# A change to a kernel

A Trainium2 kernel in raw Bass. Each change is traced through the code before it is run; then its result is given, and at the end why.

## The inputs

From the reference program:

~~~python
D_MODEL = 2048
BATCH = 1
SEQ = 256
DEPTH = 1
DEC_BATCH = 8
DEC_SEQ = 8
PAST_LEN = 2048
PAGE_SIZE = 128
HG_HEADS = 8
HG_DK = 128
HG_DV = 128
HG_WIDTH = HG_HEADS * HG_DV
HG_CHUNK = 64
DA_HEADS = 8
DA_DH = 64
DA_DV = 2 * DA_DH
DA_WIDTH = DA_HEADS * DA_DV
N_BUCKETS = 32
REL_MAX_DISTANCE = 128
Q_BLOCK = 128
D_FF = ((8 * D_MODEL // 3 + 255) // 256) * 256
RMS_EPS = 1e-6
NEG_INF = -1e30
_IN_SIZES = (HG_HEADS * HG_DK, HG_HEADS * HG_DK, HG_WIDTH, HG_WIDTH,
             2 * DA_HEADS * DA_DH, 2 * DA_HEADS * DA_DH, DA_WIDTH, D_MODEL, D_MODEL)
IN_SPLIT_POINTS = tuple(int(s) for s in np.cumsum(_IN_SIZES)[:-1])
N_IN = int(sum(_IN_SIZES))
kernel_name = 'hgrn2_diffattn_gated_hybrid_step'
_drawn_inputs = setup_inputs
def setup_inputs(seed: int = 0) -> dict:
    key = jax.random.key(seed)
    ks = jax.random.split(key, 26)
    n_pages = PAST_LEN // PAGE_SIZE
    n_used = DEC_BATCH * n_pages
    n_pool = n_used + max(1, n_used // 4)
    f32 = jnp.float32
    def nrm(k, shape, scale):
        return jax.random.normal(k, shape, f32) * scale
    def gain(k, shape):
        return 1.0 + 0.02 * jax.random.normal(k, shape, f32)
    page_table = jax.random.permutation(ks[5], n_pool)[:n_used].reshape(DEC_BATCH, n_pages).astype(jnp.int32)
    return {
        'x_prompt': nrm(ks[0], (BATCH, SEQ, D_MODEL), 1.0),
        'x_sample': nrm(ks[1], (DEC_BATCH, DEC_SEQ, D_MODEL), 1.0),
        'cache_k': nrm(ks[2], (DEPTH, n_pool, PAGE_SIZE, 2 * DA_HEADS, DA_DH), 1.0),
        'cache_v': nrm(ks[3], (DEPTH, n_pool, PAGE_SIZE, DA_HEADS, DA_DV), 1.0),
        'state_hgrn': nrm(ks[4], (DEPTH, DEC_BATCH, HG_HEADS, HG_DK, HG_DV), 0.5),
        'page_table': page_table,
        'norm_mix_pre': gain(ks[6], (DEPTH, D_MODEL)),
        'norm_mix_post': gain(ks[7], (DEPTH, D_MODEL)),
        'norm_ffn_pre': gain(ks[8], (DEPTH, D_MODEL)),
        'norm_ffn_post': gain(ks[9], (DEPTH, D_MODEL)),
        'w_in': nrm(ks[10], (DEPTH, D_MODEL, N_IN), D_MODEL ** -0.5),
        'hg_lb_logits': nrm(ks[11], (DEPTH + 1, HG_HEADS * HG_DK), 0.1),
        'hg_norm_w': gain(ks[12], (DEPTH, HG_DV)),
        'da_lambda_q1': nrm(ks[13], (DEPTH, DA_DH), 0.1),
        'da_lambda_k1': nrm(ks[14], (DEPTH, DA_DH), 0.1),
        'da_lambda_q2': nrm(ks[15], (DEPTH, DA_DH), 0.1),
        'da_lambda_k2': nrm(ks[16], (DEPTH, DA_DH), 0.1),
        'da_subln_w': gain(ks[17], (DEPTH, DA_DV)),
        'rel_bias_table': nrm(ks[18], (N_BUCKETS, 2 * DA_HEADS), 0.5),
        'w_branch_hg': nrm(ks[19], (DEPTH, HG_WIDTH, D_MODEL), HG_WIDTH ** -0.5),
        'w_branch_da': nrm(ks[20], (DEPTH, DA_WIDTH, D_MODEL), DA_WIDTH ** -0.5),
        'w_out': nrm(ks[21], (DEPTH, D_MODEL, D_MODEL), D_MODEL ** -0.5),
        'w_ffn_up': nrm(ks[22], (DEPTH, D_MODEL, 2 * D_FF), D_MODEL ** -0.5),
        'w_ffn_down': nrm(ks[23], (DEPTH, D_FF, D_MODEL), D_FF ** -0.5),
    }
def setup_inputs(seed=0):
    import zlib
    import numpy as np
    out = dict(_drawn_inputs(seed))
    spreads = {}
    factors = {'norm_mix_post': 3.429,
     'norm_ffn_pre': 3.44,
     'norm_ffn_post': 4.814,
     'hg_norm_w': 6.201,
     'da_subln_w': 4.38}
    for name, (base, spread) in spreads.items():
        noise = np.random.default_rng([zlib.crc32(name.encode()), seed]).standard_normal(out[name].shape)
        drawn = base * np.exp(spread * noise) if base else spread * noise
        out[name] = jnp.asarray(drawn.astype(out[name].dtype))
    for name, factor in factors.items():
        out[name] = (out[name] * factor).astype(out[name].dtype)
    return out
~~~

## The kernel

This version passes the check below. Parts that the changes do not touch are left out, as marked.

~~~python
from contextlib import ExitStack
import concourse.bass as bass
from concourse import mybir
ALU = mybir.AluOpType
ACT = mybir.ActivationFunctionType
AX_X = mybir.AxisListType.X
F32 = mybir.dt.float32
F32R = mybir.dt.float32r
I32 = mybir.dt.int32
P = 128
D_MODEL, D_FF = 2048, 5632
SEQ, NB, NQ = 256, 8, 8
T = SEQ + NB * NQ
# ... lines 14 to 26 left out
NEAR = P + NQ
# ... lines 28 to 63 left out
class Steps:
    def __init__(self, sem, names, lead=0):
        self.sem, self.names, self.lead, self.next = sem, names.split(), lead, 0
    def at(self, rnd, name):
        return len(self.names) * (rnd + self.lead) + self.names.index(name) + 1
    def begin(self):
        self.next = 0
    def done(self, ins, name):
        assert self.names[self.next] == name, (self.names[self.next], name)
        self.next += 1
        ins.then_inc(self.sem, 1)
    def last(self, rnd):
        return self.at(rnd, self.names[-1])
def build(nc, xT, ck, cv, st, pt, w_in, w_hg, w_da, w_out, w_up, w_dn, nrm, hgw, lbl, lamv,
          table, c_ident, c_scan, c_causal, c_own, c_hot, c_coef,
          y_T, k_T, v_T, h_p, h_s):
    with ExitStack() as ctx:
        def sb(name, shape, dt=F32, where=None):
            return (where or ctx).enter_context(nc.sbuf_tensor(name, shape, dt))
        def sem(name):
            return ctx.enter_context(nc.semaphore(name))
# ... lines 85 to 101 left out
        stage = [sb(f"stage{j}", [P, 4, T]) for j in range(2)]
# ... lines 103 to 109 left out
        scan_keep = sb("scan_keep", [P, T], F32, at_in)
        rs_all = sb("rs_all", [P, T], F32, at_in)
        causal = sb("causal", [CHUNK, CHUNKS, CHUNK], I32, at_in)
        own = sb("own", [CHUNK, NB], F32, at_in)
        lb_t = sb("lb_t", [P, 8, HEADS], F32, at_in)
        lb, omlb = lb_t[:, 6, :], lb_t[:, 7, :]
        aT = sb("aT", [CHUNK, CHUNKS, CHUNK], F32, at_in)
        at_x = ExitStack()
        x_sq = [sb(f"x_sq{j}", [P, 2, T], F32, at_x) for j in range(3)]
        x_raw = sb("x_raw", [P, KT, T], F32, at_x)
        v_all = sb("v_all", [NB * NQ, HEADS * DV], F32, at_x)
        x_sum = sb("x_sum", [P, T], F32, at_x)
        lam_in = sb("lam_in", [P, 4, DH], F32, at_x)
        lam_p = sb("lam_p", [P, 2, DH], F32, at_x)
        hot = sb("hot", [33, BIAS_L], F32, at_x)
        tab = sb("tab", [33, MAPS], F32, at_x)
        bias_vec = sb("bias_vec", [MAPS, BIAS_L], F32, at_x)
        at_x.close()
        at_r = ExitStack()
        mq, mk, mv = (sb(n, [P, T], F32, at_r) for n in ("mq", "mk", "mv"))
        s0 = sb("s0", [P, NB, DV], F32, at_r)
        mb = sb("mb", [P, 2, 2 * P], F32, at_r)
        q_rows = sb("q_rows", [P, HEADS, 32], F32, at_r)
        q_all = sb("q_all", [P, HEADS, NB * NQ], F32, at_r)
        k_all = sb("k_all", [P, HEADS, NB * NQ], F32, at_r)
        k_own = sb("k_own", [P, HEADS, NQ], F32, at_r)
        p_new = sb("p_new", [NQ, P], F32, at_r)
        near = sb("near", [P, NEAR], F32, at_r)
        far = sb("far", [P, 2], F32, at_r)
        mxk = sb("mxk", [P, 6], F32, at_r)
        l_all = sb("l_all", [P, 2], F32, at_r)
        w_row = sb("w_row", [P, 1], F32, at_r)
        mx = sb("mx", [P, 4], F32, at_r)
        nmx = sb("nmx", [P, 4], F32, at_r)
        sm = sb("sm", [P, 4], F32, at_r)
# ... lines 145 to 150 stand in the diff
        lg = fg
        G = sb("G", [P, T], F32, at_h)
        eG = sb("eG", [P, T], F32, at_h)
        kg = sb("kg", [P, T], F32, at_h)
        kd = fg
        qg = sb("qg", [P, T], F32, at_h)
        v_tok = sb("v_tok", [P, 2, P], F32, at_h)
        i_tok = sb("i_tok", [CHUNK, CHUNKS, DV], F32, at_h)
        kd_tok = sb("kd_tok", [CHUNK, CHUNKS, P], F32, at_h)
        i_own = sb("i_own", [CHUNK, NB // 2, DV], F32, at_h)
        s_at = sb("s_at", [P, 2, 3 * P], F32, at_h)
        pd2 = sb("pd2", [P, 3 * P], F32, at_h)
        pd = sb("pd", [P, 3 * P], F32, at_h)
        pdt = pd2.rearrange("p (c k) -> p c k", c=3)
        at_h.close()
        at_mix = ExitStack()
        p_keys = sb("p_keys", [P, PAGES, P], F32, at_mix)
        v_new = sb("v_new", [NQ, HEADS * DV], F32, at_mix)
        o_rows = sb("o_rows", [P, 2 * DV], F32, at_mix)
# ... lines 170 to 176 stand in the diff
        at_ring.close()
        sb("raw_kept", [P, RAW, 1024])
        at_branch = ExitStack()
        sb("below_branch", [P, 4, T], F32, at_branch)
        br = {b: [sb(f"br_{part}{b}", [P, HEADS, T], F32R, at_branch) for part in ("hi", "lo")] for b in (1, 0)}
        br_hi, br_lo = ([br[b][part] for b in range(2)] for part in range(2))
        m_hi = sb("m_hi", [P, KT, T], F32R, at_branch)
        m_lo = sb("m_lo", [P, KT, T], F32R, at_branch)
        gates = sb("gates", [P, 2, 4, T], F32, at_branch)
        at_branch.close()
        at_end = ExitStack()
        sb("below_end", [P, 4, T], F32, at_end)
        ffn = sb("ffn", [P, KT, T], F32, at_end)
        at_end.close()
        sq_sum, sq_part, rs_mix, rs_ffn = (sb(n, [P, T]) for n in ("sq_sum", "sq_part", "rs_mix", "rs_ffn"))
        h2_hi = sb("h2_hi", [P, KT, T], F32R)
        h2_lo = sb("h2_lo", [P, KT, T], F32R)
        at_out = ExitStack()
        sb("below_mixed", [P, 2 * KT, T], F32, at_out)
        mixed = sb("mixed", [P, KT, T], F32, at_out)
        at_out.close()
        hidden = sb("hidden", [P, FT_N, T])
        hid_hi = [sb(f"hid_hi{j}", [P, T], F32R) for j in range(HALVES)]
        hid_lo = [sb(f"hid_lo{j}", [P, T], F32R) for j in range(HALVES)]
        raw_landed = [sem(f"raw_landed{j}") for j in range(RING)]
        hi_ready = sem("hi_ready")
        lo_ready = sem("lo_ready")
        granule_used = sem("granule_used")
        set_done = sem("set_done")
        set_out = sem("set_out")
        stage_free = sem("stage_free")
        u_stored = sem("u_stored")
        const_landed = sem("const_landed")
        const_ready = sem("const_ready")
        x_landed = [sem(f"x_landed{q}") for q in range(8)]
        gain_landed = sem("gain_landed")
        u_pe = Steps(sem("u_pe"), "bias ss")
        u_act = Steps(sem("u_act"), "h0 s0 h1 s1 h2 s2 h3 s3 lb_e lam_e h4 s4 h5 s5 h6 s6 h7 s7 root")
        u_vec = Steps(sem("u_vec"), "ones tab l0 l1 a1 l2 a2 lb_max lb_d lam_p lam_d l3 a3 l4 a4 l5 a5 lb_s lb_r lb omlb aT lam1"
                      " lam2 neg cf l6 a6 l7 a7 sum bias_vec rs")
        copied = sem("copied")
        bias_stored = sem("bias_stored")
        new_v_turned, new_v_kept, new_v_stored = sem("new_v_turned"), sem("new_v_kept"), sem("new_v_stored")
        head_landed = sem("head_landed")
        HEAD_LOADS = 16 * 6
        h_pe = Steps(sem("h_pe"), "scores vk i_t kd_t a ds pd_t pv ds_s0 o ds_s1", 1)
        h_act = Steps(sem("h_act"), "ef tok lg eG p i_tok kd_tok pdt o_att", 1)
        h_vec = Steps(sem("h_vec"), "fg kin s max nmax G Gd qkd rc rcl pd2 pd own0 aT st1 st2 st3 st4 own1 s_new0 o s_new1", 1)
        passed = sem("passed")
        h_pool = Steps(sem("h_pool"), "stored", 1)
        head_stored = sem("head_stored")
        page_used = sem("page_used")
# ... lines 229 to 236 stand in the diff
        q_zero = sem("q_zero")
        d_pe = Steps(sem("d_pe"), "ss")
        d_act = Steps(sem("d_act"), "hh sq rt dh")
        d_vec = Steps(sem("d_vec"), "hl r n dl")
        b_act = Steps(sem("b_act"), "e hi")
        b_vec = Steps(sem("b_vec"), "yh yd sum lo")
        gates_landed, x_back = sem("gates_landed"), sem("x_back")
        m_act = Steps(sem("m_act"), "c0 c1 c2 c3 sq")
        m_vec = Steps(sem("m_vec"), "part sum", 1)
        e_pe = Steps(sem("e_pe"), "ss")
        e_act = Steps(sem("e_act"), "rt h0 sq0 h1 sq1 h2 sq2 h3 sq3 rt2")
        e_vec = Steps(sem("e_vec"), "rs n0 x0 l0 n1 x1 l1 n2 x2 l2 n3 x3 l3 rs2")
        e_pe2 = Steps(sem("e_pe2"), "p0 p1 p2 p3")
        f_act = Steps(sem("f_act"), "e")
        f_vec = Steps(sem("f_vec"), "g gs u act")
        down_done = sem("down_done")
        g_act = Steps(sem("g_act"), "c0 c1 c2 c3 c4 c5 c6 c7 q0 q1")
        g_vec = Steps(sem("g_vec"), "p0 s0 p1 s1")
        y_pe = Steps(sem("y_pe"), "ss")
        y_act = Steps(sem("y_act"), "rt")
        y_vec = Steps(sem("y_vec"), "rs n0 y0 n1 y1 n2 y2 n3 y3")
        sums_zero = sem("sums_zero")
        y_stored = sem("y_stored")
        block = ctx.enter_context(nc.Block())
        def w_granule(w, q, n):
            return w.rearrange("s q p n -> q s p n")[q][bass.ds(n, 1)].rearrange("a p n -> (a p) n")
        def load(sp, r, slot, src, first=False):
            if not first:
                sp.wait_ge(lo_ready, r - RAW + 1)
            sp.dma_start(raw[slot][:, :], src).then_inc(raw_landed[slot], 16)
        def split_hi(act, r, slot, use, first=False):
            act.wait_ge(raw_landed[slot], 16 * (use + MORE[slot]))
            if not first:
                act.wait_ge(granule_used, r - HALVES + 1)
            act.activation(w_hi[slot % HALVES][:, :], raw[slot][:, :], ACT.Copy).then_inc(hi_ready, 1)
# ... lines 272 to 331 left out
        def read_set(dve, s, to, stored):
            dve.wait_ge(stage_free, stored)
            for m in range(4):
                bank_ready(dve, s, m, 8 * s + 8)
                dve.tensor_tensor(stage[to][:, m, :], ps[:, m, 0:T], rs_all[:, :], ALU.mult).then_inc(set_out, 1)
        def hg_set(h):
            return FIRST - 1 + 2 * h
        def gate_set(g):
            return FIRST + 2 * g
        def act_head(act, q, h):
            x = stage[0]
            if q == 1:
                h_act.begin()
                act.wait_ge(set_out, 4 * hg_set(h) + 2)
# ... lines 346 to 353 left out
            if q == 3:
# ... lines 355 to 359 left out
                for m in range(2):
                    for b, (c0, c1) in enumerate(((0, P), (P, 3 * P))):
                        k = 2 * m + b
                        ins = act.activation(s_at[:, m, c0:c1], s_at[:, m, c0:c1], ACT.Exp,
                                             bias=nmx[:, k:k + 1], accum_out=sm[:, k:k + 1])
# ... lines 365 to 381 left out
        def vec_head(dve, q, h):
            def chain(ins, name):
                h_vec.done(ins, name)
                dve.wait_ge(h_vec.sem, h_vec.at(h, name))
            x = stage[0]
            if q == 1:
                h_vec.begin()
                dve.wait_ge(h_act.sem, h_act.at(h, "ef"))
                chain(dve.tensor_scalar(fg[:, :], kin[:, :], omlb[:, bass.ds(h, 1)], lb[:, bass.ds(h, 1)],
                                        ALU.mult, ALU.add), "fg")
                h_vec.done(dve.tensor_scalar(kin[:, :], fg[:, :], -1.0, 1.0, ALU.mult, ALU.add), "kin")
                dve.wait_ge(h_pe.sem, h_pe.at(h, "scores"))
                for m in range(2):
                    close = mb[:, m, :]
                    dve.scalar_tensor_tensor(s_at[:, m, 0:P], ps[:, 4 + m, 0:P], SCALE, close[:, P:2 * P],
                                             ALU.mult, ALU.add)
                    ins = dve.scalar_tensor_tensor(s_at[:, m, P:3 * P], ps[:, 4 + m, P:3 * P], SCALE, close,
                                             ALU.mult, ALU.add)
                chain(ins, "s")
                for m in range(2):
                    dve.tensor_reduce(mx[:, 2 * m:2 * m + 1], s_at[:, m, 0:P], AX_X, ALU.max)
                    ins = dve.tensor_reduce(mx[:, 2 * m + 1:2 * m + 2], s_at[:, m, P:3 * P], AX_X, ALU.max)
                chain(ins, "max")
                h_vec.done(dve.tensor_scalar(nmx[:, :], mx[:, :], -1.0, None, ALU.mult), "nmax")
            if q == 2:
                dve.wait_ge(h_act.sem, h_act.at(h, "lg"))
                chain(dve.tensor_tensor_scan(G[:, :], scan_keep[:, :], lg[:, :], 0.0, ALU.mult, ALU.add), "G")
# ... lines 409 to 413 left out
            if q == 4:
                dve.wait_ge(h_act.sem, h_act.at(h, "eG"))
                dve.tensor_tensor(qg[:, :], x[:, 0, :], eG[:, :], ALU.mult)
                dve.tensor_tensor(kg[:, :], kg[:, :], kin[:, :], ALU.mult)
                h_vec.done(dve.tensor_tensor(kd[:, :], kd[:, :], kin[:, :], ALU.mult), "qkd")
            if q == 4:
                dve.wait_ge(h_act.sem, h_act.at(h, "p"))
                chain(dve.reciprocal(rc[:, :], sm[:, :]), "rc")
                chain(dve.tensor_scalar(rc[:, 2:4], rc[:, 2:4], neg_lam[:, 0:1], None, ALU.mult), "rcl")
                spans = ((0, P), (P, 3 * P))
                for b, (c0, c1) in enumerate(spans):
                    ins = dve.tensor_scalar(pd2[:, c0:c1], s_at[:, 1, c0:c1], rc[:, 2 + b:3 + b], None, ALU.mult)
                chain(ins, "pd2")
                for b, (c0, c1) in enumerate(spans):
                    ins = dve.scalar_tensor_tensor(pd[:, c0:c1], s_at[:, 0, c0:c1], rc[:, b:b + 1],
                                                   pd2[:, c0:c1], ALU.mult, ALU.add)
                h_vec.done(ins, "pd")
            def own_part(b):
                return dve.tensor_tensor(
                    i_own[:, :, :], i_tok[:, 4:5, :].broadcast_to([CHUNK, NB // 2, DV]),
                    own[:, 4 * b:4 * b + 4].unsqueeze(2).broadcast_to([CHUNK, NB // 2, DV]), ALU.mult)
            def new_state(b, bank):
                for k in range(4 * b, 4 * b + 4):
                    last = SEQ + NQ * k + NQ - 1
                    ins = dve.scalar_tensor_tensor(s0[:, k, :], s0[:, k, :], eG[:, last:last + 1],
                                                   ps[:, bank, k % 4 * DV:(k % 4 + 1) * DV], ALU.mult, ALU.add)
# ... lines 440 to 448 left out
            if q == 7:
                dve.wait_ge(h_pe.sem, h_pe.at(h, "ds"))
                chain(dve.tensor_copy(state[:, 0, :], ps[:, 4, 0:DV]), "st1")
                for c in range(1, 4):
                    last = CHUNK * c + CHUNK - 1
                    ins = dve.scalar_tensor_tensor(state[:, c, :], state[:, c - 1, :], eG[:, last:last + 1],
                                                   ps[:, 4, c * DV:(c + 1) * DV], ALU.mult, ALU.add)
# ... lines 456 to 466 left out
        def pe_head(pe, q, h):
            x, seq = stage[0], range(SEQ // CHUNK)
# ... lines 469 to 487 left out
            if q == 1:
                pe.wait_ge(set_out, 4 * hg_set(h) + 3)
# ... lines 490 to 532 left out
        def store_set(pool, s, at, tile):
            pool.wait_ge(set_out, 4 * s + 4)
            pool.dma_start(uT[bass.ds(tile, 4)].rearrange("c p t -> p c t"), stage[at][:, :, :]).then_inc(u_stored, 16)
# ... lines 536 to 542 left out
        def freed(eng, r, ahead):
# ... lines 544 to 549 left out
            elif kind == "K":
# ... lines 551 to 555 left out
        def sync_round(sp, r):
            ring, page_of = ring_of(r), {}
            for kind, q in ring.slot:
# ... lines 559 to 561 left out
                        page_of[q] = sp.value_load(pages[0:1, bass.ds(r * PAGES + q, 1)], min_val=0, max_val=POOL - 1)
                    page = page_of[q]
                    src = (ck if kind == "K" else cv)[bass.ds(page, 1)].rearrange("a p n -> (a p) n")
                else:
                    src = w_granule(w_in, q, gate_set(r) if kind == "A" else hg_set(r + 1))
                freed(sp, r, ring.ahead[kind, q])
                sp.dma_start(raw[slot][:, :], src).then_inc(raw_landed[slot], 16)
        def act_pages(act, r, what):
            if what == "q":
                k_act.begin()
                v_act.begin()
                act.wait_ge(mix_landed, MIX_LOADS)
                for m in range(2):
                    own = slice(DH * m, DH * m + DH)
                    act.activation(by_head(q_rows[own, :, :], NQ * m, 64, 48),
                                   q_all[own, :, bass.ds(NQ * r, NQ)].rearrange("p (j e) q -> p j e q", e=2),
                                   ACT.Copy, scale=SCALE)
                k_act.done(act.activation(k_own[:, :, :], k_all[:, :, bass.ds(NQ * r, NQ)], ACT.Copy), "q")
            elif what in ("g0", "g1", "g2", "g3"):
                g = int(what[1])
                act.wait_ge(k_pe.sem, k_pe.at(r, f"s{g}"))
                w = 4 * PAGE if g < 3 else 3 * PAGE
                k_act.done(act.activation(s_all[:, g * 4 * PAGE:g * 4 * PAGE + w], ps[:, 7, 0:w],
                                          ACT.Identity, bias=far[:, 0:1]), what)
            elif what == "p":
                act.wait_ge(k_vec.sem, k_vec.at(r, "nmx"))
                k_act.done(act.activation(s_all[:, :], s_all[:, :], ACT.Exp, bias=mxk[:, 5:6],
                                          accum_out=l_all[:, 0:1]), "p")
            elif what == "sq":
                act.wait_ge(h_vec.sem, h_vec.at(r, "o"))
                act.activation(n_rs[:, :], o_hg[:, bass.ds(r, 1), :].rearrange("p a t -> p (a t)"), ACT.Square)
                k_act.done(act.activation(n_rs2[:, :], o_da[:, bass.ds(r, 1), 0:SEQ].rearrange("p a t -> p (a t)"),
                                          ACT.Square), "sq")
            elif what == "rt":
                act.wait_ge(k_pe.sem, k_pe.at(r, "ss"))
                act.activation(n_rs[:, :], ps[:, 4, 0:T], ACT.Sqrt, scale=1.0 / DV, bias=eps_c[:, 0:1])
# ... lines 598 to 603 stand in the diff
                v_act.done(act.activation(p_keys[:, 0:8, :], ps[:, 6:8, :].rearrange("p b n -> p (b n)").rearrange(
                    "p (c k) -> p c k", c=8), ACT.Copy), "p0")
            elif what == "pn":
                act.wait_ge(v_pe.sem, v_pe.at(r, "pn"))
                v_act.done(act.activation(p_new[:, :], ps[0:NQ, 7, 0:P], ACT.Copy), "pn")
            else:
                act.wait_ge(v_pe.sem, v_pe.at(r, "new"))
                act.wait_ge(k_vec.sem, k_vec.at(r, "w"))
                v_act.done(act.activation(o_rows[:, :], ps[:, 6, 0:2 * DV], ACT.Copy, scale=w_row[:, 0:1]), "o")
                act.wait_ge(v_pe.sem, v_pe.at(r, "ot"))
                v_act.done(act.activation(o_second[:, :, :].rearrange("p (j e) q -> p j e q", e=2),
                                          by_head(ps[:, 6, 2 * DV:4 * DV], NQ, 32, DV + 16), ACT.Copy), "ot")
        def vec_pages(dve, r, what):
            def chain(ins, name):
                k_vec.done(ins, name)
                dve.wait_ge(k_vec.sem, k_vec.at(r, name))
            o = o_hg[:, bass.ds(r, 1), :].rearrange("p a t -> p (a t)")
            o2 = o_da[:, bass.ds(r, 1), 0:SEQ].rearrange("p a t -> p (a t)")
            if what == "new":
                k_vec.begin()
# ... lines 624 to 629 stand in the diff
                k_vec.done(dve.tensor_reduce(mxk[:, g:g + 1], s_all[:, g * 4 * PAGE:(g + 1) * 4 * PAGE],
                                             AX_X, ALU.max), what)
            elif what == "most":
                dve.wait_ge(k_act.sem, k_act.at(r, "g3"))
                chain(dve.tensor_tensor(s_all[:, PAST - PAGE:PAST], ps[:, 7, 3 * PAGE:4 * PAGE], near[:, 0:PAGE],
                                        ALU.add), "near")
                chain(dve.tensor_reduce(mxk[:, 3:4], s_all[:, 12 * PAGE:], AX_X, ALU.max), "m3")
                chain(dve.tensor_reduce(mxk[:, 4:5], mxk[:, 0:4], AX_X, ALU.max), "mx")
                k_vec.done(dve.tensor_scalar(mxk[:, 5:6], mxk[:, 4:5], -1.0, None, ALU.mult), "nmx")
            elif what == "p1":
                dve.wait_ge(v_pe.sem, v_pe.at(r, "pt"))
                v_vec.done(dve.tensor_copy(p_keys[:, 8:16, :], ps[:, 4:6, :].rearrange("p b n -> p (b n)").rearrange(
                    "p (c k) -> p c k", c=8)), "p1")
                chain(dve.reciprocal(l_all[:, 1:2], l_all[:, 0:1]), "r")
                k_vec.done(dve.tensor_tensor(w_row[:, :], l_all[:, 1:2], cf[:, :], ALU.mult), "w")
            elif what == "norm":
# ... lines 646 to 654 stand in the diff
                dve.wait_ge(v_act.sem, v_act.at(r, "ot"))
                v_vec.done(dve.tensor_tensor(
                    o_da[:, :, bass.ds(SEQ + NQ * r, NQ)].rearrange("p (j e) q -> p j e q", e=2),
                    o_second[:, :, :].rearrange("p (j e) q -> p j e q", e=2),
                    by_head(ps[:, 6, 2 * DV:4 * DV], 0, 32, DV + 16), ALU.add), "o")
        def new_scores(pe, r):
            k_pe.begin()
            v_pe.begin()
            pe.wait_ge(k_act.sem, k_act.at(r, "q"))
            for e in range(2):
                for j in range(4):
                    h = 2 * j + e
                    ins = pe.matmul(ps[32 * j:32 * j + 32, 7, 0:NQ], q_rows[:, h, :], k_own[:, h, :],
                                    start=e == 0, stop=e == 1)
            k_pe.done(ins, "new")
        def scores(pe, r, g):
            for p in range(QUAD * g, QUAD * g + QUAD):
                pe.wait_ge(*landed(r, ("K", p)))
            if g:
                pe.wait_ge(k_act.sem, k_act.at(r, f"g{g - 1}"))
            else:
                pe.wait_ge(k_vec.sem, k_vec.at(r, "new"))
            at = ring_of(r).slot["K", QUAD * g]
            for e in range(2):
                for j in range(4):
                    h = 2 * j + e
                    ins = pe.matmul(ps[32 * j:32 * j + 32, 7, :], q_rows[:, h, :],
                                    raw_all[:, at:at + QUAD, h * PAGE:(h + 1) * PAGE], start=e == 0, stop=e == 1)
            k_pe.done(ins, f"s{g}")
        def turn(pe, r):
            pe.wait_ge(k_act.sem, k_act.at(r, "p"))
            pe.wait_ge(h_vec.sem, h_vec.last(r))
            for t in range(PAGES):
                ins = pe.transpose(ps[:, (6, 7, 4, 5)[t // 4], t % 4 * P:(t % 4 + 1) * P],
                                   s_all[:, t * PAGE:(t + 1) * PAGE], ident[:, :])
            v_pe.done(ins, "pt")
        def turn_new(pe, r):
            pe.wait_ge(v_act.sem, v_act.at(r, "p0"))
            v_pe.done(pe.transpose(ps[0:NQ, 7, 0:P], s_all[:, PAST:], ident[:, :]), "pn")
        def norm_sums(pe, r):
            pe.wait_ge(k_act.sem, k_act.at(r, "sq"))
            pe.wait_ge(v_vec.sem, v_vec.at(r, "p1"))
            pe.matmul(ps[:, 4, 0:T], ones[:, :], n_rs[:, :], start=True, stop=True)
            k_pe.done(pe.matmul(ps[:, 5, 0:SEQ], ones[:, :], n_rs2[:, :], start=True, stop=True), "ss")
        def values(pe, r, g):
            for p in range(QUAD * g, QUAD * g + QUAD):
                if p == PAGES // 2:
                    pe.wait_ge(v_vec.sem, v_vec.at(r, "p1"))
                if p == PAGES - 1:
                    pe.wait_ge(v_act.sem, v_act.at(r, "pn"))
                    pe.wait_ge(v_n_landed, 16 * r + 16)
                pe.wait_ge(*landed(r, ("V", p)))
                slot = ring_of(r).slot["V", p]
                for j in range(4):
                    ins = pe.matmul(ps[32 * j:32 * j + 32, 6, 0:2 * DV], p_keys[:, p, 32 * j:32 * j + 32],
                                    raw[slot][:, 2 * DV * j:2 * DV * (j + 1)], start=p == 0, stop=False)
                ins.then_inc(page_used, 1)
        def new_values(pe, r):
            for j in range(4):
                ins = pe.matmul(ps[32 * j:32 * j + 32, 6, 0:2 * DV], p_new[:, 32 * j:32 * j + 32],
                                v_new[:, 2 * DV * j:2 * DV * (j + 1)], start=False, stop=True)
            v_pe.done(ins, "new")
        def turn_back(pe, r):
            pe.wait_ge(v_act.sem, v_act.at(r, "o"))
            for e in range(2):
                ins = pe.transpose(ps[:, 6, 2 * DV + e * P:2 * DV + (e + 1) * P], o_rows[:, e * DV:(e + 1) * DV],
                                   ident[:, :])
            v_pe.done(ins, "ot")
        def act_round(act, r):
            full = not isinstance(r, int)
            act_pages(act, r, "q")
# ... lines 726 to 731 stand in the diff
                if full:
                    round_hi(act, r, "D", q)
                if q == 0:
                    act_head(act, 8, r)
                if q == 1:
                    act_pages(act, r, "g3")
                if q == 2:
                    act_pages(act, r, "p")
                if q == 3:
                    act_pages(act, r, "sq")
                if q == 4:
# ... lines 743 to 750 stand in the diff
        def vec_round(dve, r):
            full = not isinstance(r, int)
            for q in range(1, 8):
                round_lo(dve, r, "A", q)
# ... lines 755 to 760 stand in the diff
                    vec_pages(dve, r, "m1")
            for q in range(8):
                if full:
                    round_lo(dve, r, "D", q)
                if q == 0:
                    read_set(dve, gate_set(r), 1, SETS_U + 2 + r)
                    vec_pages(dve, r, "m2")
                if q == 1:
                    vec_head(dve, 9, r)
                if q == 2:
                    vec_head(dve, 10, r)
# ... lines 772 to 778 stand in the diff
            vec_pages(dve, r, "o")
        def pe_round(pe, r):
            full = not isinstance(r, int)
            at = 8 * FIRST + 16 * r
            def granule(s, d, q):
                in_products(pe, d, q, lambda m: pe.wait_ge(set_out, 4 * s + m - 3))
            def next_head(q):
                if full:
                    granule(hg_set(r + 1), at + 8 + q, q)
            for q in range(8):
                granule(gate_set(r), at + q, q)
                pe_head(pe, q, r)
                if q == 0:
                    new_scores(pe, r)
                if q in (1, 3, 5):
                    scores(pe, r, q // 2)
            next_head(0)
            scores(pe, r, 3)
            pe_head(pe, 8, r)
            next_head(1)
            next_head(2)
            turn(pe, r)
            next_head(3)
            turn_new(pe, r)
            values(pe, r, 0)
            next_head(4)
            values(pe, r, 1)
            next_head(5)
            norm_sums(pe, r)
            values(pe, r, 2)
            next_head(6)
            values(pe, r, 3)
            new_values(pe, r)
            next_head(7)
            turn_back(pe, r)
        def pool_round(pool, r):
# ... lines 815 to 827 left out
        s_flat = stage[0][:, :, :].rearrange("p m t -> p (m t)")[:, 0:HEADS * NB * NQ]
        def branch_w(j, q):
            return w_granule(w_hg if q < 4 else w_da, q % 4, j)
        def act_branch(act, j, first=False):
            for q in range(8):
                r = R_BRANCH + 8 * j + q
                split_hi(act, r, q, r_use(R_BRANCH + q) + j)
                if first and q == 1:
                    act.wait_ge(d_pe.sem, d_pe.at(0, "ss"))
                    d_act.done(act.activation(s_flat, ps[:, 4, :], ACT.Sqrt, scale=1.0 / DV, bias=eps_c[:, 0:1]), "rt")
# ... lines 838 to 849 left out
        def act_merged(act, j):
            act.wait_ge(b_vec.sem, b_vec.at(j, "sum"))
            b_act.done(act.activation(m_hi[:, bass.ds(4 * j, 4), :], stage[0][:, :, :], ACT.Copy), "hi")
        def vec_branch(dve, j, first=False):
            def chain(ins, name, st=b_vec, rnd=j):
                st.done(ins, name)
                dve.wait_ge(st.sem, st.at(rnd, name))
            for q in range(8):
                r = R_BRANCH + 8 * j + q
                split_lo(dve, r, q)
                if first and q == 1:
                    dve.wait_ge(d_act.sem, d_act.at(0, "rt"))
                    chain(dve.reciprocal(s_flat, s_flat), "r", d_vec, 0)
                    chain(dve.scalar_tensor_tensor(
                        o_da[:, :, SEQ:], o_da[:, :, SEQ:], hg_w[:, 1:2], s_flat.rearrange("p (h t) -> p h t", h=HEADS),
                        ALU.mult, ALU.mult), "n", d_vec, 0)
                if first and q == 2:
                    dve.wait_ge(d_act.sem, d_act.at(0, "dh"))
                    for b in range(2):
                        ins = dve.scalar_tensor_tensor(br_lo[1][:, half[b], :], o_da[:, half[b], :],
                                                       1.0 - LAM_INIT, br_hi[1][:, half[b], :].bitcast(F32),
                                                       ALU.mult, ALU.subtract)
# ... lines 872 to 876 left out
                if q == 5:
# ... lines 878 to 882 left out
                    b_vec.done(dve.tensor_tensor(stage[0][:, :, :], ps[:, 0:4, 0:T], gates[:, 0], ALU.mult), "yh")
        def vec_merge(dve, j):
            dve.wait_ge(granule_used, R_BRANCH + 8 * j + 8)
            b_vec.done(dve.tensor_tensor(stage[1][:, :, :], ps[:, 4:8, 0:T], gates[:, 1], ALU.mult), "yd")
            dve.wait_ge(b_vec.sem, b_vec.at(j, "yd"))
            b_vec.done(dve.tensor_tensor(stage[0][:, :, :], stage[0][:, :, :], stage[1][:, :, :], ALU.add), "sum")
        def vec_merged(dve, j):
            dve.wait_ge(b_act.sem, b_act.at(j, "hi"))
            b_vec.done(dve.tensor_tensor(m_lo[:, bass.ds(4 * j, 4), :], stage[0][:, :, :],
                                         m_hi[:, bass.ds(4 * j, 4), :].bitcast(F32), ALU.subtract), "lo")
        def pe_branch(pe, j, first=False):
            for q in range(8):
# ... lines 895 to 898 left out
                if first and q == 1:
                    pe.wait_ge(d_act.sem, d_act.at(0, "sq"))
# ... lines 901 to 914 left out
        def act_set_out(act, s):
# ... lines 916 to 924 left out
            m_act.done(act.activation(stage[1][:, :, :], mixed[:, bass.ds(4 * s, 4), :], ACT.Square), "sq")
        def vec_set_out(dve, s):
            m_vec.begin()
            dve.wait_ge(m_act.sem, m_act.at(s, "sq"))
            vec_squares(dve, stage[1], m_vec, s, "part", "sum")
# ... lines 930 to 960 left out
        def act_hidden(act, j, first=False):
            for q in range(8 if first else 0, 16):
# ... lines 963 to 965 left out
                if q == 10:
                    f_act.begin()
                    act.wait_ge(f_vec.sem, f_vec.at(j, "g"))
                    f_act.done(act.activation(stage[1][:, :, :], stage[0][:, :, :], ACT.Sigmoid), "e")
# ... lines 970 to 973 left out
        def times_root(dve, dst, bank):
            return dve.tensor_tensor(dst[:, :, :], ps[:, bank:bank + 4, 0:T],
                                     rs_ffn[:, :].unsqueeze(1).broadcast_to([P, 4, T]), ALU.mult)
        def vec_hidden(dve, j, first=False):
            def chain(ins, name):
                f_vec.done(ins, name)
                dve.wait_ge(f_vec.sem, f_vec.at(j, name))
            for q in range(8 if first else 0, 16):
                split_lo(dve, R_UP + 16 * j + q, q % 8)
                if first and q == 9:
                    dve.wait_ge(e_act.sem, e_act.at(0, "rt2"))
                    e_vec.done(dve.reciprocal(rs_ffn[:, :], rs_ffn[:, :]), "rs2")
# ... lines 986 to 988 left out
                if q == 9:
                    f_vec.begin()
                    dve.wait_ge(granule_used, R_UP + 16 * j + 8)
                    chain(times_root(dve, stage[0], 0), "g")
                if q == 11:
                    dve.wait_ge(f_act.sem, f_act.at(j, "e"))
                    chain(dve.tensor_tensor(stage[0][:, :, :], stage[0][:, :, :], stage[1][:, :, :], ALU.mult), "gs")
        def vec_up(dve, j):
            dve.wait_ge(granule_used, R_UP + 16 * j + 16)
            f_vec.done(times_root(dve, stage[1], 4), "u")
            dve.wait_ge(f_vec.sem, f_vec.at(j, "u"))
            f_vec.done(dve.tensor_tensor(hidden[:, bass.ds(4 * j, 4), :], stage[0][:, :, :], stage[1][:, :, :],
                                         ALU.mult), "act")
            dve.wait_ge(f_vec.sem, f_vec.at(j, "act"))
        def pe_hidden(pe, j, first=False):
            for q in range(16):
# ... lines 1005 to 1013 left out
                if first and q < 8 and q % 2:
                    b = q // 2
                    pe.wait_ge(e_act.sem, e_act.at(0, f"sq{b}"))
                    for m in range(4):
                        ins = pe.matmul(ps[:, 4, 0:T], ones[:, :], stage[b % 2][:, m, :],
# ... lines 1019 to 1039 left out
        def act_out_sq(act, pas):
# ... lines 1041 to 1043 left out
            for b in range(2):
                k = 8 * pas + 4 * b
                g_act.done(act.activation(stage[b][:, :, :], ffn[:, k:k + 4, :], ACT.Square), f"q{b}")
        def vec_out_sq(dve, pas):
            g_vec.begin()
            for b in range(2):
                dve.wait_ge(g_act.sem, g_act.at(pas, f"q{b}"))
                vec_squares(dve, stage[b], g_vec, pas, f"p{b}", f"s{b}")
# ... lines 1052 to 1074 left out
        def act_rest(act):
            act.wait_ge(k_vec.sem, k_vec.at(LAST, "og"))
# ... lines 1077 to 1080 left out
            d_act.done(act.activation(s_flat.rearrange("p (h t) -> p h t", h=HEADS), o_da[:, :, SEQ:], ACT.Square), "sq")
# ... lines 1082 to 1091 left out
            e_act.done(act.activation(rs_mix[:, :], ps[:, 0, 0:T], ACT.Sqrt, scale=1.0 / D_MODEL,
                                      bias=eps_c[:, 0:1]), "rt")
            for b in range(4):
# ... lines 1095 to 1100 left out
                e_act.done(act.activation(stage[b % 2][:, :, :], o_all[:, 4 * b:4 * b + 4, :], ACT.Square), f"sq{b}")
# ... lines 1102 to 1123 left out
            y_act.done(act.activation(rs_mix[:, :], ps[:, 0, 0:T], ACT.Sqrt, scale=1.0 / D_MODEL,
                                      bias=eps_c[:, 0:1]), "rt")
        def vec_rest(dve):
# ... lines 1127 to 1143 left out
            def chain(ins, name, st=e_vec):
                st.done(ins, name)
                dve.wait_ge(st.sem, st.at(0, name))
            dve.wait_ge(e_act.sem, e_act.at(0, "rt"))
            chain(dve.reciprocal(rs_mix[:, :], rs_mix[:, :]), "rs")
            dve.wait_ge(x_back, 16)
            for b in range(4):
                for g in range(4 * b, 4 * b + 4):
                    ins = dve.scalar_tensor_tensor(mixed[:, g, :], mixed[:, g, :], nrm_w[:, 1, g:g + 1],
                                                   rs_mix[:, :], ALU.mult, ALU.mult)
# ... lines 1154 to 1157 left out
                for g in range(4 * b, 4 * b + 4):
                    ins = dve.scalar_tensor_tensor(h2_lo[:, g, :], o_all[:, g, :], nrm_w[:, 2, g:g + 1],
                                                   h2_hi[:, g, :].bitcast(F32), ALU.mult, ALU.subtract)
# ... lines 1161 to 1181 left out
            dve.wait_ge(y_act.sem, y_act.at(0, "rt"))
            chain(dve.reciprocal(rs_mix[:, :], rs_mix[:, :]), "rs", y_vec)
            for b in range(4):
                for g in range(4 * b, 4 * b + 4):
                    ins = dve.scalar_tensor_tensor(ffn[:, g, :], ffn[:, g, :], nrm_w[:, 3, g:g + 1],
                                                   rs_mix[:, :], ALU.mult, ALU.mult)
# ... lines 1188 to 1190 left out
        def pe_rest(pe):
# ... lines 1192 to 1199 left out
            pe.wait_ge(e_act.sem, e_act.at(0, "rt"))
# ... lines 1201 to 1246 left out
        def _(act):
            for steps in (h_act, k_act, v_act):
# ... lines 1249 to 1284 left out
        def _(dve):
            def chain(ins, name):
                u_vec.done(ins, name)
                dve.wait_ge(u_vec.sem, u_vec.at(0, name))
            for steps in (h_vec, k_vec, v_vec):
# ... lines 1290 to 1293 left out
            def lower_bounds():
# ... lines 1295 to 1299 left out
                chain(dve.tensor_tensor(lam_p[:, :, :], lam4[:, 0], lam4[:, 1], ALU.mult), "lam_p")
                u_vec.done(dve.tensor_reduce(lam_s[:, 0:2], lam_p[:, :, :], AX_X, ALU.add), "lam_d")
            def lower_bounds_end():
                dve.wait_ge(u_act.sem, u_act.at(0, "lam_e"))
                chain(dve.tensor_tensor(lb_t[:, 5, :], lb_t[:, 3, :], lb_t[:, 4, :], ALU.add), "lb_s")
                chain(dve.reciprocal(lb_t[:, 5, :], lb_t[:, 5, :]), "lb_r")
                chain(dve.tensor_tensor(lb, lb_t[:, 3, :], lb_t[:, 5, :], ALU.mult), "lb")
                u_vec.done(dve.tensor_scalar(omlb, lb, -1.0, 1.0, ALU.mult, ALU.add), "omlb")
# ... lines 1308 to 1310 left out
                u_vec.done(dve.tensor_scalar(neg_lam[:, :], lam_s[:, 5:6], -1.0, None, ALU.mult), "neg")
                chain(dve.scalar_tensor_tensor(cf[:, :], lam_s[:, 5:6], coef[:, 1:2], coef[:, 0:1],
                                               ALU.mult, ALU.add), "cf")
            for q in range(8):
                dve.wait_ge(u_act.sem, u_act.at(0, f"h{q}"))
                for g in (2 * q, 2 * q + 1):
                    ins = dve.scalar_tensor_tensor(x_lo[:, g, :], x_raw[:, g, :], nrm_w[:, 0, g:g + 1],
                                                   x_hi[:, g, :].bitcast(F32), ALU.mult, ALU.subtract)
# ... lines 1319 to 1331 left out
            chain(dve.reciprocal(rs_all[:, :], rs_all[:, :]), "rs")
# ... lines 1333 to 1342 left out
            read_set(dve, hg_set(0), 0, SETS_U + 1)
# ... lines 1344 to 1348 left out
        def _(pe):
            for steps in (h_pe, k_pe, v_pe):
                pe.sem_inc(steps.sem, len(steps.names))
            def plain(n, v=None):
                for q in range(8):
                    in_products(pe, 8 * n + q, q, lambda m: pe.wait_ge(set_out, 4 * n + m - 3))
                    if q == 3 and v is not None:
                        pe.wait_ge(set_out, 4 * n)
                        for m in range(4):
                            ins = pe.transpose(ps[0:NB * NQ, 4 + v, m * P:(m + 1) * P], stage[v][:, m, SEQ:T], ident[:, :])
# ... lines 1359 to 1378 left out
        def _(pool):
# ... lines 1380 to 1397 left out
            pool.dma_start(near[:, :], bass.AP(bias_rows.tensor, P - 1, rows + [[BIAS_L - 1, NQ], [1, NEAR]])).then_inc(mix_landed, 16)
# ... lines 1399 to 1408 left out
def bucket(dist):
    import math
    import numpy as np
    near = 16
    n = np.float32(max(dist, 1))
    far = near + int(np.log(n / np.float32(near)) / np.float32(math.log(128 / near)) * np.float32(near))
    return dist if dist < near else min(far, 31)
# ... lines 1416 to 1478 left out
~~~

## The check

Each version is built for the chip and then run in the instruction-level simulator with its race detector on. The run must end, and the outputs must be finite and agree with the reference within bounds. A version can fail by a data race, a semaphore race, a deadlock, NaN or inf, wrong values, a read of memory that it has not written, or a refusal by the build. The simulator fills memory that was never written with NaN and refuses most reads of bytes that still belong to an earlier tile.

## Change 1, to the kernel above

~~~diff
--- before.py
+++ after.py
@@ -145,6 +145,7 @@
         rc = sb("rc", [P, 4], F32, at_r)
         state = sb("state", [P, 4, DV], F32, at_r)
         s_all = sb("s_all", [P, PAST + NQ], F32, at_r)
+        n_e = sb("n_e", [P, T], F32, at_r)
         at_h = ExitStack()
         kin = sb("kin", [P, T], F32, at_h)
         fg = sb("fg", [P, T], F32, at_h)
@@ -170,7 +171,6 @@
         o_second = sb("o_second", [P, HEADS, NQ], F32, at_mix)
         n_rs = sb("n_rs", [P, T], F32, at_mix)
         n_rs2 = sb("n_rs2", [P, SEQ], F32, at_mix)
-        n_e = sb("n_e", [P, T], F32, at_mix)
         at_mix.close()
         at_r.close()
         at_in.close()
@@ -229,8 +229,8 @@
         mix_landed = sem("mix_landed")
         v_n_landed = sem("v_n_landed")
         k_pe = Steps(sem("k_pe"), "new s0 s1 s2 s3 ss", 1)
-        k_act = Steps(sem("k_act"), "q g0 g1 g2 g3 p sq rt silu", 1)
-        k_vec = Steps(sem("k_vec"), "new m0 m1 m2 near m3 mx nmx r w rs on rs_da silu da og", 1)
+        k_act = Steps(sem("k_act"), "q silu g0 g1 g2 g3 p sq rt", 1)
+        k_vec = Steps(sem("k_vec"), "new silu m0 m1 m2 near m3 mx nmx r w rs on rs_da da og", 1)
         v_pe = Steps(sem("v_pe"), "pt pn new ot", 1)
         v_act = Steps(sem("v_act"), "p0 pn o ot", 1)
         v_vec = Steps(sem("v_vec"), "p1 o", 1)
@@ -598,6 +598,7 @@
                 k_act.done(act.activation(n_rs2[:, :], ps[:, 5, 0:SEQ], ACT.Sqrt, scale=1.0 / DV,
                                           bias=eps_c[:, 0:1]), "rt")
             elif what == "silu":
+                act.wait_ge(set_out, 4 * hg_set(r) + 4)
                 k_act.done(act.activation(n_e[:, :], stage[0][:, 3, :], ACT.Sigmoid), "silu")
             elif what == "p0":
                 act.wait_ge(v_pe.sem, v_pe.at(r, "pt"))
@@ -624,6 +625,9 @@
                 v_vec.begin()
                 dve.wait_ge(k_pe.sem, k_pe.at(r, "new"))
                 k_vec.done(dve.tensor_tensor(s_all[:, PAST:], ps[:, 7, 0:NQ], near[:, PAGE:], ALU.add), "new")
+            elif what == "silu":
+                dve.wait_ge(k_act.sem, k_act.at(r, "silu"))
+                k_vec.done(dve.tensor_tensor(n_e[:, :], n_e[:, :], stage[0][:, 3, :], ALU.mult), "silu")
             elif what in ("m0", "m1", "m2"):
                 g = int(what[1])
                 dve.wait_ge(k_act.sem, k_act.at(r, f"g{g}"))
@@ -646,9 +650,8 @@
                 dve.wait_ge(k_act.sem, k_act.at(r, "rt"))
                 chain(dve.reciprocal(n_rs[:, :], n_rs[:, :]), "rs")
                 k_vec.done(dve.scalar_tensor_tensor(o, o, hg_w[:, 0:1], n_rs[:, :], ALU.mult, ALU.mult), "on")
-                k_vec.done(dve.reciprocal(n_rs2[:, :], n_rs2[:, :]), "rs_da")
-                dve.wait_ge(k_act.sem, k_act.at(r, "silu"))
-                chain(dve.tensor_tensor(n_e[:, :], n_e[:, :], stage[0][:, 3, :], ALU.mult), "silu")
+            elif what == "norm_da":
+                chain(dve.reciprocal(n_rs2[:, :], n_rs2[:, :]), "rs_da")
                 k_vec.done(dve.scalar_tensor_tensor(o2, o2, hg_w[:, 1:2], n_rs2[:, :], ALU.mult, ALU.mult), "da")
                 k_vec.done(dve.tensor_tensor(o, o, n_e[:, :], ALU.mult), "og")
             else:
@@ -726,6 +729,8 @@
             for q in range(1, 8):
                 round_hi(act, r, "A", q)
                 act_head(act, q, r)
+                if q == 1:
+                    act_pages(act, r, "silu")
                 if q in (3, 5, 7):
                     act_pages(act, r, f"g{q // 2 - 1}")
             for q in range(8):
@@ -743,8 +748,8 @@
                     act_pages(act, r, "p0")
                 if q == 5:
                     act_pages(act, r, "pn")
-            act_pages(act, r, "rt")
-            act_pages(act, r, "silu")
+                if q == 6:
+                    act_pages(act, r, "rt")
             if full:
                 round_hi(act, r + 1, "A", 0)
             act_pages(act, r, "o")
@@ -755,6 +760,8 @@
                 if q == 1:
                     vec_pages(dve, r, "new")
                 vec_head(dve, q, r)
+                if q == 2:
+                    vec_pages(dve, r, "silu")
                 if q == 4:
                     vec_pages(dve, r, "m0")
                 if q == 6:
@@ -772,7 +779,10 @@
                     vec_pages(dve, r, "most")
                 if q == 4:
                     vec_pages(dve, r, "p1")
-            vec_pages(dve, r, "norm")
+                if q == 6:
+                    vec_pages(dve, r, "norm")
+                if q == 7:
+                    vec_pages(dve, r, "norm_da")
             if full:
                 round_lo(dve, r + 1, "A", 0)
                 read_set(dve, hg_set(r + 1), 0, SETS_U + 1)
~~~

### Trace

1. The diff in order.
   - `n_e` `[P, T]` (1280 bytes a partition) moves from `at_mix` to `at_r`, behind `s_all`, so `at_h` and `at_mix` start 1280 bytes higher.
   - `k_act` names become "q silu g0 g1 g2 g3 p sq rt". `k_vec` names become "new silu m0 m1 m2 near m3 mx nmx r w rs on rs_da da og".
   - ACT "silu" gains a wait on `set_out`, and reads `stage[0][:, 3, :]`.
   - The DVE product `n_e * stage[0][:, 3, :]` becomes its own piece "silu". "norm" is cut, and "norm_da" holds `rs_da` (now chained), `da` and `og`.
   - ACT issues "silu" at A granule 1 and "rt" at D granule 6. DVE issues "silu" at A2, "norm" at D6 and "norm_da" at D7.

2. Does every `done` meet its name? `Steps.done` asserts the order.
   - ACT: "q" with `k_act.begin()`, silu at A1, g0, g1, g2 at A3, A5, A7, g3 at D1, p at D2, sq at D3, rt at D6. That is nine names in list order.
   - DVE: new at A1, silu at A2, m0 at A4, m1 at A6, m2 at D0, then near, m3, mx, nmx in "most", r and w in "p1" at D4, rs and on at D6, rs_da, da, og at D7. That is sixteen names in list order.
   - The counts are unchanged at 9 and 16, so the `sem_inc(len(names))` lead and `at(r, ...)` agree. With lead 1, round 0 silu gives 9 + 2 = 11 on ACT.

3. Does the early sigmoid read finished data? `set_out` rises four times per set, and set s, slice 3 is done at 4s + 4. The added wait is `4 * hg_set(r) + 4`, exactly slice 3 of the set in `stage[0]`. The set is read before round r begins: the prologue does it for 0, and the end of round r - 1 for the others. The wait can be met, and the data is right.

4. Can the early steps block? ACT at A1: `act_head` needs `set_out`, then silu. DVE at A1: "new" needs PE's new scores, which need ACT "q", already issued. DVE `vec_head` q 1 needs `ef`, and at q 2 needs `lg`. DVE silu needs only ACT silu, issued at A1. No arrow points back.

5. Can rt at D6 block? PE order is `next_head(4)`, `values(1)`, `next_head(5)`, `norm_sums`, `values(2)`, `next_head(6)`. ACT has issued its D6 split before rt, and DVE its D6 lo before "norm". `norm_sums` needs `sq` (ACT D3), `p1` (DVE D4) and, by PE order, granule D5 hi and lo. All precede rt and norm. `values(1)` needs `p1`; `pn` (ACT D5), on which only page 15 waits, precedes rt as well. D7 splits come after rt, but `norm_sums` comes before `next_head(7)`. In the last round, `full` is false: the q loop still runs, so rt, norm and norm_da are issued. This closes without a cycle.

6. Are banks 4 and 5 safe while ACT reads them at D6? After `norm_sums` PE writes bank 6 in `values`, `new_values` and `turn_back`, and bank 7's last writer is `turn_new`. The printed evacuations in `read_set` use banks 0 to 3. DVE `p1` reads banks 4 and 5 earlier, and PE waits for it before `ss`. The next head's wait before it writes bank 4 is left out. The rt read is earlier on ACT than before, and "rt" now holds the last count of `k_act`.

7. Does DVE's same-engine data have waits? The Trainium skill, on VectorE perf modes, says DRAIN does not make a read after write safe.
   - `rs_da` feeds `da`: chained now.
   - `on` writes o, `og` reads it: the `rs_da` chain waits for a count above `on`.
   - The silu product feeds `og`: chains `near`, `m3`, `mx`, `rs` wait for higher counts first.
   - `rs` feeds `on`: chained.
   - `n_rs2` comes from ACT rt: DVE waits for rt in "norm", ahead of "norm_da" on the same queue.

   The removed wait on silu is restated in the DVE piece.

8. Who may overwrite `n_e` or `stage[0]` too soon? ACT's silu of round r + 1 overwrites `n_e`, which DVE `og` of round r reads. ACT waits for `set_out` of `hg_set(r + 1)`, and DVE issues that `read_set` after `norm_da`. ScalarE and VectorE queues are strict FIFO by the Trainium skill's PSUM page, and the printed `qkd` step already lets one increment cover the two products before it. So `og` is done. `read_set(hg_set(r + 1), 0, ...)` overwrites slice 3: ACT's read ended before DVE's silu wait passed, and DVE's own read ended before the `near` chain. Closed on both.

9. Is the new `n_e` place disturbed in a round? It must live from A1 to D7. Inside `at_r` it lies outside both `at_h` and `at_mix`. In its old place, offset 15872 of `at_mix`, it would have met `s_at` (15872 to 18944 of `at_h`), so the move is what makes the early write legal. `at_h` and `at_mix` shift together, so their mutual overlaps keep the same bytes.

10. What lies under the new places at the start? From the start of `at_r`, unpadded: `at_r` reached 26796, so `n_e` is 26796 to 28076. `x_raw` is 7680 to 28160. Its printed readers are done before the hg set: DVE `x_lo` is ahead of `set_out` on the same queue, behind DVE's wait for ACT's `h{q}`. Now `kin` is 28076 to 29356 and meets `v_all` (28160 to 32256), read by the new-v store. Could ACT write `kin` before that store ends? Formerly `fg`, 28076 to 29356, met `v_all`, and its printed write follows `ef`. An order before `fg` therefore comes through `ef` or an earlier DVE wait. A DVE wait ahead of `read_set(hg_set(0), 0, ...)` covers ACT too, through `set_out`. The deciding prologue lines are left out, so this remains a small doubt.

11. Further shifts: `eG` now meets `x_sum`, and `v_tok` meets `hot` or perhaps `bias_vec`. `v_tok` holds the turned `mv`. `bias_vec` goes to DRAM before the head loads can bring `mb`, but the wait on them is left out. Nothing printed contradicts the order.

12. Space: `at_h` is 22016 bytes, `at_mix` was 17152, so this branch's top rises by 1280. `at_ring` and the constants are left out, so the total cannot be formed. The growth is small beside the 97280 bytes overlaid by `at_branch`, and the persistent `hidden` follows. No operand kind is new: ACT and DVE on SBUF fp32.

13. Weighing: names, waits, bank use and value order all close. The riskiest new access is ACT's write of `n_e` in round r + 1 against `og` in round r, closed by `act.wait_ge(set_out, 4 * hg_set(r) + 4)`. Left over are the `kin` and `v_all` overlap, which could be a race, and the unknown space total. The forecast is that the version passes.

Verdict before the run: it passes the check (chance of passing: 80 in 100).

### Result

The version passed the check. It also gave the right result on a Trainium2 chip.

## Why change 1 passed

A near version failed with a data race:

~~~text
RaceCondition: Single-core race (core 0)
WRITE(stage0) without proper synchronization with prior op READ(stage0) which is Activation instruction #92, but this WRITE is only synchronized with Activation instructions through #86.
Prior Instruction I-2006 : ACT Activation out=[dt.float32@n_e_set:[[320, 128], [1, 320]]] in=[dt.float32@stage0_set+960:[[1280, 128], [1, 320]], 0, 1, 0] func=ActivationFunctionType.Sigmoid  update:S[k_act]++1
[cut]
~~~

From that version to this one:

~~~diff
--- before.py
+++ after.py
@@ -599,4 +599,5 @@
                                           bias=eps_c[:, 0:1]), "rt")
             elif what == "silu":
+                act.wait_ge(set_out, 4 * hg_set(r) + 4)
                 k_act.done(act.activation(n_e[:, :], stage[0][:, 3, :], ACT.Sigmoid), "silu")
             elif what == "p0":
~~~

The easiest place to break is the early Sigmoid on ACT, which reads `stage[0][:, 3, :]` at granule A1. `read_set` fills that buffer slice by slice on DVE, and slice m = 3 is the fourth increment of `set_out`. The printed wait in `act_head` at q 1 asks only for `4 * hg_set(h) + 2`, two slices. `act.wait_ge(set_out, 4 * hg_set(r) + 4)` asks for the fourth, so the Sigmoid follows the write it needs.

The near version lacks only that line. Its message names the Sigmoid on `stage0_set+960` (3 × 320 elements, slice 3) as the prior read, and a later write to `stage0` that is synchronized with ACT only through #86, not #92. That write is likely `read_set`'s product for m = 3 of the same set; the message does not name it. The next set's write is an unlikely partner, since DVE waits for `k_act.at(r, "silu")` before it.

Before the change the Sigmoid stood after "rt", which waits for PE "ss" and so for DVE "p1", long after `read_set`. The move lost that indirect order. The deciding rule comes from the code's semaphore counts and the message.

Overwriting `n_e` is covered too: the next set's count follows DVE "og".

The trace in hindsight. The forecast was right. Step 3 decided it: it matched `4 * hg_set(r) + 4` to slice 3, though it did not set this against the weaker `+ 2` in `act_head`. Step 8 closed the reuse of `n_e` and `stage[0]`, and the offsets in steps 9 and 12 (15872, 18944, 22016) recount correctly. One statement in step 5 is false: `values(1)` does not need `p1`. It covers pages 4 to 7, and the wait stands at `p == PAGES // 2`, page 8, in `values(2)`. The conclusion holds, since `norm_sums` itself waits for `p1`, which DVE issues at D4, before "norm". Steps 6, 10, 11 and 12 rested partly on left-out lines: the next head's wait before bank 4, the order of `kin` against the `v_all` store, the wait behind `bias_vec`, and the space total. The passing run settles for the checker that the kernel is built and that no race is reported there. The chip run gave the right result, which alone does not prove those orders.

To carry over. When a read of a buffer filled slice by slice is moved earlier on another engine, check that a wait ahead of it reaches the count of the very slice it reads, since a neighbour's wait may cover only earlier slices and the old position may have supplied the order indirectly.
